# Adaptive-norm transformer block with attention, gated recurrence and routed experts

A Trainium2 kernel in Tile, and a series of changes to it. Each change is traced through the code, then its result is given.

The kernel keeps 256 tokens as two tiles of 128 partitions, normalises them, and multiplies by weights streamed by DMA into the "ring" slots, with both operands of the first columns' products split into a high and a low float32r part for three matmuls. `first_columns` works through the input features in groups: `features(g)` fills `hr` and `hl` from the transposed input `yT`, `column(g, c)` accumulates a pair of "acc" PSUM tiles, and `add` collects the partial sums in `z`. The modulation vectors are computed on VectorE by `ada`, one column of `mod` per fetched weight tile, and the generators `attention` and `hgrn` are stepped between the later columns. After `merge` and `project`, the experts gather tokens with one-hot matmuls, run their products and scatter the results back. Semaphores and slots follow from the tile accesses, and a slot passes to the next tile of its tag once its last reader is done.

## The inputs

The reference program's inputs, by name, type and shape:

~~~text
x: float32 [1, 256, 2048]
c: float32 [1, 2048]
positions: int32 [1, 256]
w_ada: float32 [1, 2048, 12288]
b_ada: float32 [1, 12288]
g_norm1: float32 [1, 2048]
w_in: float32 [1, 2048, 10312]
g_head: float32 [1, 8, 128]
hg_lower_bounds: float32 [2, 1024]
w_attn_up: float32 [1, 1024, 2048]
w_hgrn_up: float32 [1, 1024, 2048]
w_out: float32 [1, 2048, 2048]
g_norm2: float32 [1, 2048]
w_router_group: float32 [1, 2048, 4]
b_router_group: float32 [1, 4]
w_router_expert: float32 [1, 2048, 32]
b_router_expert: float32 [1, 32]
w_exp_gate: float32 [1, 32, 2048, 512]
w_exp_up: float32 [1, 32, 2048, 512]
w_exp_down: float32 [1, 32, 512, 2048]
g_final: float32 [2048]
~~~

## The kernel

This version passes the check below. Parts that the changes do not touch are left out, as marked.

~~~python
from contextlib import ExitStack
import numpy as np
import concourse.bass as bass
from concourse import mybir
F32 = mybir.dt.float32
F32R = mybir.dt.float32r
I32 = mybir.dt.int32
AF = mybir.ActivationFunctionType
OP = mybir.AluOpType
AX = mybir.AxisListType
PSUM = bass.MemoryType.PSUM
D = 2048
S = 256
KT = D // 128
EPS = 1e-6
ATT_SCALE = 128 ** -0.5
IDX_SCALE = 512 ** -0.5
TOPK = 64
NEG = -1.0e30
LOWEST = -3.0e38
TAKEN = -3.3e38
C_HQ, C_HF, C_HI, C_HOG, C_GA, C_GH = 2120, 3144, 4168, 5192, 6216, 8264
N_EXP, CAP, FF = 32, 64, 512
FIRST_GROUPS = ((0, 1), (1, 3), (4, 5), (9, 7))
FIRST_STEPS, PRODUCT_STEPS = 2, 1
ADA_SKIP = 9
SH1, SC1, GT1, SH2, SC2, GT2 = range(6)
ADA_ORDER = [(part, j) for part in (SC2, SH2, GT1, GT2) for j in range(KT)]
OUT_CHUNKS = tuple((512 * i, 512) for i in range(4))
GATE2_ROWS = ((), (), (0, 1), (2, 3))
FIRST_COLS = [(0, 512), (512, 512), (1024, 512), (1536, 292), (1828, 292), (2120, 512), (2632, 512),
              (C_HF, 512), (C_HI, 512), (C_HF + 512, 512), (C_HI + 512, 512)]
GATHERS = (2, 2) + (4,) * 7
DOWN_CHUNKS = OUT_CHUNKS
LAST_CHUNKS = DOWN_CHUNKS[:3] + ((1536, 256), (1792, 256))
R2, XG = 6, 18
RING, T2 = 5, 18
def _two_pi():
    parts, rest = [], 2 * np.pi
    for _ in range(2):
        m, e = np.frexp(rest)
        p = float(np.ldexp(np.floor(m * 4096), e - 12))
        parts.append(p)
        rest -= p
    return parts + [float(np.float32(rest))]
TWO_PI = _two_pi()
K_ID, K_IOTA, K_KEEP = 0, 128, 192
K_U, K_V, K_SU, K_NC, K_INV, K_CH, K_N = 192, 320, 448, 576, 704, 800, 802
def constants():
    k = np.zeros((128, K_N), np.float32)
    i = np.arange(128)
    same = (i[:, None] // 64) == (i[None, :] // 64)
    k[:, K_ID:K_ID + 128] = np.eye(128)
    k[:, K_U:K_U + 128] = same & (i[:, None] <= i[None, :])
    k[:, K_V:K_V + 128] = same & (i[:, None] > i[None, :])
    k[:, K_SU:K_SU + 128] = i[:, None] < i[None, :]
    k[:, K_NC:K_NC + 128] = i[None, :] > i[:, None]
    for c0, dim in ((K_INV, 128), (K_INV + 64, 64)):
        k[:, c0:c0 + dim // 2] = np.power(np.float32(10000.0), -np.arange(0, dim, 2, dtype=np.float32) / np.float32(dim))
    k[:, K_IOTA:K_IOTA + 64] = np.arange(64)
    k[:, K_CH] = i < 64
    k[:, K_CH + 1] = i >= 64
    return k
def pieces(j0, nk):
    n = -(-nk // 4)
    for i in range(n):
        a, b = nk * i // n, nk * (i + 1) // n
        yield j0 + a, b - a
def _blocks():
    for j0, nk in FIRST_GROUPS:
        for c0, n in FIRST_COLS:
            for j, m in pieces(j0, nk):
                yield "w_in", j, m, c0, n
    taken = {c0 for c0, _ in FIRST_COLS}
    for c0 in range(C_HF, C_GH + D, 512):
# ... lines 76 to 82 left out
PLACES = {}
# ... lines 84 to 87 left out
def packed(arrays):
    out = {n: np.empty(size, np.float32) for n, size in _end.items()}
    for (name, j, c, n), (_, off, shape) in PLACES.items():
        m = shape[1]
        w = arrays[name][0, 128 * j:128 * (j + m), c:c + n].reshape(m, 128, n)
        out[name][off:off + 128 * m * n] = w.transpose(1, 0, 2).reshape(-1)
    out["w_ada"] = np.ascontiguousarray(arrays["w_ada"][0].T)
    for name in ("w_exp_gate", "w_exp_up"):
        out[name] = np.ascontiguousarray(arrays[name][0].reshape(N_EXP, 4, 4, 128, FF).transpose(0, 1, 3, 2, 4))
    out["w_exp_down"] = np.ascontiguousarray(
        arrays["w_exp_down"][0].reshape(N_EXP, 4, 128, 4, 512).transpose(0, 3, 2, 1, 4))
    return out
class Block:
    def __init__(self, nc, tc, a):
        self.nc, self.tc, self.a = nc, tc, a
        with ExitStack() as ctx:
            self.ctx = ctx
            self.cst = ctx.enter_context(tc.tile_pool(name="cst", bufs=1))
            self.big = ctx.enter_context(tc.tile_pool(name="big", bufs=1))
            self.psum = ctx.enter_context(tc.tile_pool(name="ps", bufs=1, space=PSUM))
            self.n = 0
            self.sec = "a"
            with tc.tile_pool(name="dense", bufs=1, reuse_waits="tile") as self.dn:
                self.prepare()
                self.side = [self.attention(), self.hgrn()]
                self.first_columns()
                self.middle_columns()
                self.merge()
                self.project()
            with tc.tile_pool(name="moe", bufs=1, reuse_waits="tile") as self.moe:
                self.experts()
    def name(self, s):
        self.n += 1
        return f"{self.sec}_{s}{self.n}"
    def t8(self, shape, dt=F32):
        return self.big.tile(shape, dt, name=self.name("t8"), tag="t8", bufs=8)
    def t2(self, shape, dt=F32, tag="t2"):
        return self.dn.tile(shape, dt, name=self.name("t2"), tag=tag, bufs=T2)
    def t1(self, shape, dt=F32):
        return self.dn.tile(shape, dt, name=self.name("t1"), tag="t1", bufs=6)
    def sm(self, shape, dt=F32):
        n = int(np.prod(shape[1:]))
        return self.dn.tile(shape, dt, name=self.name("sm"), tag="sm" if n <= 32 else "smm", bufs=40 if n <= 32 else 8)
    def keep(self, shape, dt=F32):
        return self.cst.tile(shape, dt, name=self.name("c"))
    def keepd(self, shape, dt=F32):
        return self.dn.tile(shape, dt, name=self.name("d"))
    def step(self, n=1):
        sec = self.sec
        for _ in range(n):
            while self.side:
                try:
                    next(self.side[0])
                    break
                except StopIteration:
                    self.side.pop(0)
        self.sec = sec
    def acc(self):
        return self.psum.tile([128, 512], F32, name=self.name("acc"), tag="acc", bufs=4)
    def misc(self):
        return self.psum.tile([128, 512], F32, name=self.name("ps"), tag="misc", bufs=4)
    def unit(self, key):
        array, off, shape = PLACES[key]
        t = self.big.tile(shape, F32, name=self.name("u"), tag="ring", bufs=RING)
        n = int(np.prod(shape[1:]))
        self.nc.sync.dma_start(t.rearrange("p a b -> p (a b)"),
                               self.a[array][off:off + 128 * n].rearrange("(p n) -> p n", n=n))
        return t
    def rsqrt(self, v, n):
        nc = self.nc
        sh = self.sm([128, 32], I32)
        nc.vector.tensor_scalar(sh[:, :n], v.bitcast(I32), 1, None, op0=OP.logical_shift_right)
        yi = self.sm([128, 32], I32)
        nc.vector.tensor_scalar(yi[:, :n], sh[:, :n], -1.0, float(0x5F3759DF), op0=OP.mult, op1=OP.add)
        y = yi.bitcast(F32)[:, :n]
        t, u = self.sm([128, 32]), self.sm([128, 32])
        for third in (True, False):
            nc.vector.tensor_mul(t[:, :n], y, v)
            nc.vector.tensor_mul(t[:, :n], t[:, :n], y)
            if third:
                nc.vector.tensor_scalar(t[:, :n], t[:, :n], -1.0, 1.0, op0=OP.mult, op1=OP.add)
                nc.vector.tensor_scalar(u[:, :n], t[:, :n], 0.375, 0.5, op0=OP.mult, op1=OP.add)
                nc.vector.tensor_mul(t[:, :n], t[:, :n], u[:, :n])
                nc.vector.scalar_tensor_tensor(y, t[:, :n], 1.0, y, op0=OP.add, op1=OP.mult)
            else:
                nc.vector.tensor_scalar(t[:, :n], t[:, :n], -0.5, 1.5, op0=OP.mult, op1=OP.add)
                nc.vector.tensor_mul(y, y, t[:, :n])
        return y
    def mean_eps(self, ss, n):
        v = self.sm([128, 32])
        self.nc.vector.tensor_scalar(v[:, :ss.shape[-1]], ss, 1.0 / n, EPS, op0=OP.mult, op1=OP.add)
        return v[:, :ss.shape[-1]]
    def split_psum(self, ps, hi, lo, scale=1.0):
        nc = self.nc
        nc.scalar.activation(hi, ps, AF.Copy, scale=scale)
        if scale == 1.0:
            nc.vector.tensor_sub(lo, ps, hi.bitcast(F32))
        else:
            nc.vector.scalar_tensor_tensor(lo, ps, scale, hi.bitcast(F32), op0=OP.mult, op1=OP.subtract)
    def split_w(self, raw, n):
        nc = self.nc
        m = raw.shape[1]
        hi = self.dn.tile([128, m, n], F32R, name=self.name("wr"), tag="wr", bufs=3)
        lo = self.dn.tile([128, m, n], F32R, name=self.name("wl"), tag="wl", bufs=3)
        nc.scalar.activation(hi, raw, AF.Copy)
        nc.vector.tensor_sub(lo, raw, hi.bitcast(F32))
        return hi, lo
# ... lines 195 to 208 left out
    def three(self, out, lr, ll, hi, lo, start, stop):
        mm = self.nc.tensor.matmul
        mm(out, lr, hi, start=start, stop=False)
        mm(out, lr, lo, start=False, stop=False)
        mm(out, ll, hi, start=False, stop=stop)
    def prepare(self):
# ... lines 215 to 218 left out
        kd = self.keepd([128, K_N - K_KEEP])
        self.ca = self.keepd([128, D])
        nc.sync.dma_start(self.ca, a["c"].to_broadcast([128, D]))
        nc.sync.dma_start(k, a["consts"][:, 0:K_KEEP])
        self.xt = []
        for t in range(2):
            x = self.t8([128, D])
            nc.sync.dma_start(x, a["x"][0, t * 128:(t + 1) * 128, :])
            self.xt.append(x)
        rows = self.dn.tile([128, 128], F32, name="rows")
        nc.scalar.dma_start(rows[0:96], a["b_ada"].rearrange("o (r f) -> (o r) f", f=128))
        nc.scalar.dma_start(rows[96:112], a["g_norm1"].rearrange("o (r f) -> (o r) f", f=128))
        nc.scalar.dma_start(rows[112:128], a["g_norm2"].rearrange("o (r f) -> (o r) f", f=128))
        q.dma_start(kd, a["consts"][:, K_KEEP:])
        grow = self.dn.tile([16, 128], F32, name="grow")
        q.dma_start(grow, a["g_final"].rearrange("(r f) -> r f", f=128))
        self.k, self.grow = k, grow
        self.ident = k[:, K_ID:K_ID + 128]
        self.U, self.V, self.SU, self.NC = [kd[:, i - K_KEEP:i - K_KEEP + 128] for i in (K_U, K_V, K_SU, K_NC)]
        self.inv = kd[:, K_INV - K_KEEP:K_INV - K_KEEP + 96]
        self.half = kd[:, K_CH - K_KEEP:K_CH - K_KEEP + 2]
        posi = self.keepd([128, 2], I32)
        q.dma_start(posi, a["positions"].rearrange("o (t p) -> (o p) t", p=128))
        self.posi = posi
        ones = self.keep([128, 128])
        nc.vector.memset(ones, 1.0)
        self.ones = ones
        nc.scalar.activation(self.ca, self.ca, AF.Silu)
        self.mod = [self.keep([128, 16]) if part in (SH2, SC2) else self.keepd([128, 16]) for part in range(6)]
        self.ada_i, self.ada_call = 0, 0
        cols = self.keep([128, 128])
        ps = self.misc()
        nc.tensor.transpose(ps[:, :128], rows, self.ident)
        nc.vector.tensor_copy(cols, ps[:, :128])
        self.cols = cols
        self.bsc = self.keepd([128, 32])
        nc.vector.tensor_scalar(self.bsc[:, :16], cols[:, 16:32], 1.0, None, op0=OP.add)
        nc.vector.tensor_scalar(self.bsc[:, 16:], cols[:, 64:80], 1.0, None, op0=OP.add)
    def first_norm(self):
        nc = self.nc
        self.yT = [self.t8([128, 8, 256]) for _ in range(2)]
        s1 = self.sm([128, 2])
        ss = self.sm([128, 4])
        scr = self.misc()
        for c in range(4):
            nc.scalar.activation(scr, self.xt[0][:, c * 512:(c + 1) * 512], AF.Square, accum_out=ss[:, c:c + 1])
        nc.vector.tensor_tensor_reduce(self.yT[1].rearrange("p a b -> p (a b)"), self.xt[1], self.xt[1], 1.0, 0.0, OP.mult,
                                       OP.add, s1[:, 1:2])
        nc.vector.tensor_reduce(s1[:, 0:1], ss, axis=AX.X, op=OP.add)
        r = self.rsqrt(self.mean_eps(s1, D), 2)
        dg = []
        for t in range(2):
            dg.append(self.t1([128, 128]))
            nc.scalar.activation(dg[t], self.ident, AF.Copy, scale=r[:, t:t + 1])
        for g in range(4):
            for t in range(2):
                ps = self.misc()
                for i in range(4):
                    j = 4 * g + i
                    nc.tensor.matmul(ps[:, i * 128:(i + 1) * 128], self.xt[t][:, j * 128:(j + 1) * 128], dg[t],
                                     start=True, stop=True)
                nc.scalar.activation(self.yT[g // 2][:, (g % 2) * 4:(g % 2) * 4 + 4, t * 128:(t + 1) * 128],
                                     ps.rearrange("p (i q) -> p i q", i=4), AF.Copy)
    def lower_bounds(self):
        self.sec = "lb"
        nc, a = self.nc, self.a
        lb = []
        for r in range(2):
            x = self.keepd([8, 128])
            nc.sync.dma_start(x, a["hg_lower_bounds"][r:r + 1, :].rearrange("o (h d) -> (o h) d", d=128))
            lb.append(x)
        mx = self.t1([8, 128])
        nc.vector.tensor_max(mx, lb[0], lb[1])
        for x in lb:
            nc.vector.tensor_sub(x, x, mx)
            nc.scalar.activation(x, x, AF.Exp)
        nc.vector.tensor_add(mx, lb[0], lb[1])
        nc.vector.reciprocal(mx, mx)
        nc.vector.tensor_mul(mx, mx, lb[0])
        nc.vector.tensor_scalar(lb[0], mx, 0.5, 0.5, op0=OP.mult, op1=OP.add)
        nc.vector.tensor_scalar(lb[1], mx, -0.5, 0.5, op0=OP.mult, op1=OP.add)
        ps = self.misc()
        for i in range(2):
            nc.tensor.transpose(ps[:, 8 * i:8 * i + 8], lb[i], self.ident[:8, :8])
        self.lbc = self.keepd([128, 16])
        nc.vector.tensor_copy(self.lbc, ps[:, 0:16])
        ps = self.misc()
        nc.tensor.transpose(ps[:, :16], self.grow, self.ident[:16, :16])
        self.gfin = self.keep([128, 16])
        nc.vector.tensor_copy(self.gfin, ps[:, :16])
    def ada(self, part, j):
        w = self.big.tile([128, D], F32, name=self.name("u"), tag="ring", bufs=RING)
        r = 128 * (KT * part + j)
        self.nc.sync.dma_start(w, self.a["w_ada"][r:r + 128, :])
        return lambda: self.nc.vector.tensor_tensor_reduce(w, w, self.ca, 1.0, 0.0, OP.mult, OP.add, self.mod[part][:, j:j + 1])
    def next_ada(self):
        self.ada_call += 1
        if self.ada_i < len(ADA_ORDER) and self.ada_call % ADA_SKIP:
            self.ada(*ADA_ORDER[self.ada_i])()
            self.ada_i += 1
    def gate_rows(self, part, b, out):
        nc = self.nc
        f = slice(4 * b, 4 * b + 4)
        col = self.sm([128, 4])
        nc.vector.tensor_add(col, self.mod[part][:, f], self.cols[:, KT * part:KT * part + KT][:, f])
        dg = self.t2([128, 512])
        for i in range(4):
            nc.scalar.activation(dg[:, i * 128:(i + 1) * 128], self.ident, AF.Copy, scale=col[:, i:i + 1])
        ps = self.misc()
        nc.tensor.matmul(ps, self.ones, dg, start=True, stop=True)
        nc.scalar.activation(out, ps, AF.Copy)
    def first_columns(self):
        self.sec = "first"
        nc, a = self.nc, self.a
        cols = FIRST_COLS
        z = [[None] * len(cols) for _ in range(2)]
        self.og = [[None] * 2 for _ in range(2)]
        self.f = [[None] * 2 for _ in range(2)]
        self.v = [[None] * 2 for _ in range(2)]
        groups = FIRST_GROUPS
        last = len(groups) - 1
        todo = [[(part, j) for j in range(j0, j0 + nk) for part in (SC1, SH1)] for j0, nk in groups]
        def features(g):
            j0, nk = groups[g]
            f = slice(j0, j0 + nk)
            G = self.sm([128, nk, 2])
            nc.vector.tensor_add(G[:, :, 0], self.mod[SC1][:, f], self.bsc[:, f])
            nc.vector.tensor_mul(G[:, :, 0], G[:, :, 0], self.cols[:, 96 + j0:96 + j0 + nk])
            nc.vector.tensor_add(G[:, :, 1], self.mod[SH1][:, f], self.cols[:, f])
            rest = []
            for i in range(nk):
                j = j0 + i
                h = self.t1([128, 256])
                hr, hl = self.hr[j // 8][:, j % 8, :], self.hl[j // 8][:, j % 8, :]
                nc.scalar.activation(h, self.yT[j // 8][:, j % 8, :], AF.Identity, scale=G[:, i, 0:1], bias=G[:, i, 1:2])
                nc.scalar.activation(hr, h, AF.Copy)
                rest.append((hl, h, hr))
            for hl, h, hr in rest:
                nc.vector.tensor_sub(hl, h, hr.bitcast(F32))
        def column(g, c):
            (j0, nk), (c0, n) = groups[g], cols[c]
            acc = [self.acc(), self.acc()]
            for u0, m in pieces(j0, nk):
                raw = self.unit(("w_in", u0, c0, n))
                for q in range(0, m, 2):
                    hi, lo = self.split_w(raw[:, q:min(q + 2, m), :], n)
                    for jj in range(min(2, m - q)):
                        j = u0 + q + jj
                        for t in range(2):
                            lr, ll = self.left_h(j, t)
                            self.three(acc[t][:, :n], lr, ll, hi[:, jj, :], lo[:, jj, :], j == j0, j == j0 + nk - 1)
            return acc
        def add(g, c, acc):
            c0, n = cols[c]
            for t in range(2):
                if g == 0:
                    if c >= 7:
                        z[t][c] = zh[t][:, c - 7, :]
                    elif n == 512:
                        z[t][c] = self.t2([128, 512])
                    else:
                        z[t][c] = self.zi[t][:, c0 - 1536:c0 - 1536 + n]
                    nc.scalar.activation(z[t][c], acc[t][:, :n], AF.Copy)
                else:
                    nc.vector.tensor_add(z[t][c], z[t][c], acc[t][:, :n])
        with self.tc.manual_schedule():
            blocks = [self.ada(*block) for block in todo[0]]
            self.first_norm()
            self.hr = [self.t8([128, 8, 256], F32R) for _ in range(2)]
            self.hl = [self.t8([128, 8, 256], F32R) for _ in range(2)]
            self.zi = [self.dn.tile([128, 584], F32, name=self.name("zi"), tag="zi", bufs=2) for _ in range(2)]
            zh = [self.t8([128, 4, 512]) for _ in range(2)]
            for sums in blocks:
                sums()
            features(0)
            before, blocks = None, []
            for g in range(last):
                ahead, k = todo[g + 1], len(cols) - 2
                for c in range(len(cols)):
                    acc = column(g, c)
                    fetched = [self.ada(*block) for block in ahead[len(ahead) * c // k:len(ahead) * (c + 1) // k]]
                    for sums in blocks:
                        sums()
                    blocks = fetched
                    if before:
                        add(*before)
                    if c == len(cols) - 1:
                        features(g + 1)
                    before = g, c, acc
            add(*before)
        self.zq = [z[t][0:2] for t in range(2)]
        self.zkv = [z[t][2] for t in range(2)]
        self.ziq = [self.zi[t][:, 0:512] for t in range(2)]
        self.zik = [self.zi[t][:, 512:584] for t in range(2)]
        self.sq = [z[t][5:7] for t in range(2)]
        for c in range(len(cols)):
            add(last, c, column(last, c))
            if 5 <= c <= 6:
                for t in range(2):
                    self.gate2(z[t][c], z[t][c], self.t2([128, 512]))
            if c > 4:
                self.step(FIRST_STEPS)
            if c == 0:
                self.lower_bounds()
                self.router_weights()
            if c in (7, 9):
                self.forget(c // 9, [z[t][c] for t in range(2)])
            if c in (8, 10):
                for t in range(2):
                    self.v[t][c // 10] = z[t][c]
    def forget(self, hh, z):
        nc = self.nc
        AB = []
        for i in range(2):
            ps = self.misc()
            self.spread(self.lbc[:, 8 * i + 4 * hh:8 * i + 4 * hh + 4], ps)
            x = self.t2([128, 512])
            nc.scalar.activation(x, ps, AF.Copy)
            AB.append(x)
        A, B = AB
        for t in range(2):
            f = z[t]
            nc.scalar.activation(f, f, AF.Tanh, scale=0.5)
            nc.vector.tensor_mul(f, f, B)
            nc.vector.tensor_add(f, f, A)
            self.f[t][hh] = f
    def left_h(self, j, t):
        s = slice(t * 128, (t + 1) * 128)
        return self.hr[j // 8][:, j % 8, s], self.hl[j // 8][:, j % 8, s]
    def rope_tables(self):
# ... lines 449 to 451 left out
        for t in range(2):
            pf = self.sm([128, 1])
            nc.vector.tensor_copy(pf, self.posi[:, t:t + 1])
            ang = self.t1([128, 96])
# ... lines 456 to 487 left out
    def attention(self):
# ... lines 489 to 522 left out
        for t in range(2):
            nk = 128 * (t + 1)
            w = self.sm([128, 8])
            nc.vector.tensor_scalar(w, self.zik[t][:, 64:72], float(np.float32(IDX_SCALE)), None, op0=OP.mult)
            sc = self.t1([128, 256])
            for h in range(8):
# ... lines 529 to 534 left out
                if h == 0:
                    nc.vector.tensor_scalar(sc[:, :nk], r[:, :nk], w[:, 0:1], None, op0=OP.mult)
                else:
                    nc.vector.scalar_tensor_tensor(sc[:, :nk], r[:, :nk], w[:, h:h + 1], sc[:, :nk], op0=OP.mult, op1=OP.add)
            yield
# ... lines 540 to 542 left out
            for r in range(TOPK // 8):
                m8 = self.sm([128, 8])
                nc.vector.max(m8, sc[:, :nk])
                nc.vector.match_replace(sc[:, :nk], m8, sc[:, :nk], TAKEN)
# ... lines 547 to 562 left out
        for t in range(2):
            nk = 128 * (t + 1)
            for g in range(2):
# ... lines 566 to 572 left out
                P = []
                for i2 in range(2):
# ... lines 575 to 581 left out
                    L = self.t2([128, 2, 256])
                    for i in range(2):
                        nc.vector.scalar_tensor_tensor(L[:, i, :nk], v[:, i, :], float(np.float32(ATT_SCALE)), bias[t],
                                                       op0=OP.mult, op1=OP.add)
                    mx = self.sm([128, 2])
                    nc.vector.tensor_reduce(mx, L[:, :, :nk], axis=AX.X, op=OP.max, negate=True)
                    sm = self.sm([128, 2])
                    for i in range(2):
                        nc.scalar.activation(L[:, i, :nk], L[:, i, :nk], AF.Exp, bias=mx[:, i:i + 1], accum_out=sm[:, i:i + 1])
                    nc.vector.reciprocal(sm, sm)
                    for i in range(2):
                        nc.scalar.activation(L[:, i, :nk], L[:, i, :nk], AF.Copy, scale=sm[:, i:i + 1])
                    P.append(L)
                yield
# ... lines 596 to 609 left out
    def dense_columns(self, c0):
        ps = [self.acc(), self.acc()]
        self.product("w_in", KT, c0, 512, self.left_h, ps)
        return ps
    def gate2(self, dst, ps, tmp):
        self.nc.scalar.activation(tmp, ps, AF.Tanh, scale=0.5)
        self.nc.vector.scalar_tensor_tensor(dst, tmp, 1.0, ps, op0=OP.add, op1=OP.mult)
    def middle_columns(self):
        self.sec = "hcol"
        nc, a = self.nc, self.a
        self.hog_columns()
        self.gates()
        while self.side:
            self.step()
# ... lines 624 to 637 left out
    def heads(self, x):
        return x.rearrange("p (h d) -> p h d", d=128)
    def hgrn(self):
# ... lines 641 to 652 left out
        for hh in range(2):
            for t in range(2):
# ... lines 655 to 666 left out
                qd, kd, ke = self.t2([128, 512]), self.t2([128, 512]), self.t2([128, 512])
                dec = self.sm([128, 4, 2])
                nc.scalar.activation(qd, cum, AF.Exp)
                nc.scalar.activation(kd, cum, AF.Exp, scale=-1.0)
# ... lines 671 to 677 left out
                T = []
# ... lines 679 to 697 left out
                for c in range(2):
# ... lines 699 to 711 left out
                    if st is None:
                        nc.vector.tensor_copy(new, self.heads(up))
                    else:
                        for h in range(4):
                            nc.vector.scalar_tensor_tensor(new[:, h, :], st[:, h, :], dec[:, h, c:c + 1],
# ... lines 717 to 722 left out
                s2 = self.t1([128, 128])
                ss = self.sm([128, 4])
                for h in range(4):
                    nc.scalar.activation(s2, on[:, h, :], AF.Square, accum_out=ss[:, h:h + 1])
# ... lines 727 to 742 left out
    def spread(self, col, ps):
        nc = self.nc
        dg = self.t2([128, 512])
        for i in range(4):
            nc.vector.tensor_scalar(dg[:, i * 128:(i + 1) * 128], self.ident, col[:, i:i + 1], None, op0=OP.mult)
        nc.tensor.matmul(ps, self.ones, dg, start=True, stop=True)
    def gates(self):
        self.sec = "gate"
        self.sig = [[None] * 8 for _ in range(2)]
        for c in range(8):
            ps = self.dense_columns(C_GA + 512 * c)
            for t in range(2):
                g = self.t2([128, 512])
                self.nc.scalar.activation(g, ps[t], AF.Tanh, scale=0.5)
                self.sig[t][c] = g
    def left_of(self, pair):
        def left(j, t):
            s = slice(t * 128, (t + 1) * 128)
            return pair[0][:, j, s], pair[1][:, j, s]
        return left
    def left_m(self, j, t):
        s = slice(t * 128, (t + 1) * 128)
        return self.mT[j // 8][0][:, j % 8, s], self.mT[j // 8][1][:, j % 8, s]
# ... lines 766 to 786 left out
    def router_weights(self):
        nc, a = self.nc, self.a
        q = nc.sync
        wr = self.keepd([128, KT, 36])
        q.dma_start(wr[:, :, 0:4], a["w_router_group"][0].rearrange("(j p) e -> p j e", p=128))
        q.dma_start(wr[:, :, 4:36], a["w_router_expert"][0].rearrange("(j p) e -> p j e", p=128))
        br = self.keepd([128, 36])
        q.dma_start(br[:, 0:4], a["b_router_group"].to_broadcast([128, 4]))
        q.dma_start(br[:, 4:36], a["b_router_expert"].to_broadcast([128, 32]))
        self.wr, self.br = wr, br
        self.rev = self.keepd([128, 8])
        nc.vector.tensor_scalar(self.rev, self.k[:, K_IOTA:K_IOTA + 8], -1.0, 8.0, op0=OP.mult, op1=OP.add)
    def router_bias(self):
        nc = self.nc
        sh2, G2 = self.mod[SH2], self.mod[SC2]
        nc.vector.tensor_add(sh2, sh2, self.cols[:, KT * SH2:KT * SH2 + KT])
        nc.vector.tensor_add(G2, G2, self.bsc[:, KT:2 * KT])
        nc.vector.tensor_mul(G2, G2, self.cols[:, 112:128])
        tr = self.sm([128, 36])
        nc.vector.tensor_scalar(tr, self.wr[:, 0, :], sh2[:, 0:1], None, op0=OP.mult)
        for j in range(1, KT):
# ... lines 808 to 812 left out
    def project(self):
# ... lines 814 to 818 left out
        chunks = OUT_CHUNKS
        ss = [self.sm([128, len(chunks)]) for _ in range(2)]
        rt = self.misc()
        for c, (c0, n) in enumerate(chunks):
# ... lines 823 to 839 left out
            for t in range(2):
# ... lines 841 to 844 left out
                if t:
                    nc.vector.tensor_copy(xT, tp[:, :n])
                else:
                    nc.scalar.activation(xT, tp[:, :n], AF.Copy)
                for i in range(n // 128):
                    nc.tensor.matmul(rt[:, 64 * t:64 * t + 36], xT[:, i * 128:(i + 1) * 128], self.wr[:, c0 // 128 + i, :],
                                     start=c == 0 and i == 0 and t == 0, stop=c == len(chunks) - 1 and i == n // 128 - 1,
                                     skip_group_check=True)
        rstd = self.keep([128, 2])
        v = self.sm([128, 2])
        for t in range(2):
            nc.vector.tensor_reduce(v[:, t:t + 1], ss[t], axis=AX.X, op=OP.add)
        r = self.rsqrt(self.mean_eps(v, D), 2)
        nc.vector.tensor_copy(rstd, r)
        self.rstd = rstd
        assert self.ada_i == len(ADA_ORDER)
        self.xs = [[self.t8([128, D], F32R) for _ in range(2)] for _ in range(2)]
        for c in range(4):
# ... lines 863 to 866 left out
    def route(self, rt):
        self.sec = "route"
        nc = self.nc
        V = nc.vector
        T = lambda n, m: self.sm([128, n, m])
# ... lines 872 to 876 left out
        def first(v, r, n):
            mx, eq, m = T(r, 1), T(r, n), T(r, 1)
            V.tensor_reduce(mx, v, axis=AX.X, op=OP.max)
            V.tensor_tensor(eq, v, mx.to_broadcast([128, r, n]), op=OP.is_equal)
            V.tensor_mul(eq, eq, self.rev[:, None, 0:n].to_broadcast([128, r, n]))
            V.tensor_reduce(m, eq, axis=AX.X, op=OP.max)
            V.tensor_tensor(eq, eq, m.to_broadcast([128, r, n]), op=OP.is_equal)
            return mx, eq
# ... lines 885 to 922 left out
        V.tensor_scalar(self.over, self.pos, float(CAP) - 0.5, None, op0=OP.is_gt)
        cnt = self.sm([128, 1])
        V.tensor_reduce(cnt, self.over.rearrange("p t e -> p (t e)"), axis=AX.X, op=OP.add)
        V.tensor_mul(self.over, self.over, self.comb)
# ... lines 927 to 935 left out
    def room(self, shape):
        tag, pool = self.ring_order[self.ring_i % len(self.ring_order)]
        self.ring_i += 1
        bufs = {"ring": RING, "t8": 8, "ring2": R2}[tag]
        return pool.tile(shape, F32, name=self.name("u"), tag=tag, bufs=bufs)
    def slot(self, src, shape):
        t = self.room(shape)
        if shape[2] == 512:
            self.nc.sync.dma_start(t.rearrange("p j f -> p (j f)"), src.rearrange("p j f -> p (j f)"))
        else:
            self.nc.sync.dma_start(t, src)
        return t
    def mt(self, shape, tag, bufs, dt=F32):
        return self.moe.tile(shape, dt, name=self.name(tag), tag=tag, bufs=bufs)
    def experts(self):
        self.sec = "moe"
        nc, a = self.nc, self.a
        self.ring_i = 0
        self.ring_order = [("ring", self.big)] * RING + [("t8", self.big)] * 1 + [("ring2", self.moe)] * R2
        self.z = self.x2
        self.we = wg, wu, wd = a["w_exp_gate"], a["w_exp_up"], a["w_exp_down"]
# ... lines 957 to 961 left out
        def places(g):
            P[g] = self.places(sum(GATHERS[:g]), GATHERS[g])
            xg[g] = []
        def block(e, u):
            g, i = group[e]
            if u == 0:
                gu[e] = self.acc()
            w = [self.slot(w[e, u], [128, 4, FF]) for w in (wg, wu)]
            if g == 0:
                self.gather(P[g], xg[g], 4 * u + 4)
            for jj in range(4):
                j = 4 * u + jj
                for k in range(2):
                    nc.tensor.matmul(gu[e][64 * k:64 * k + 64, :], xg[g][j][:, CAP * i:CAP * i + CAP], w[k][:, jj, :],
                                     start=j == 0, stop=j == KT - 1, skip_group_check=True)
        last = N_EXP - 2
        waiting = None
        with self.tc.manual_schedule():
            places(0)
            for e0 in range(0, N_EXP, 2):
                e1 = e0 + 1
                g, i = group[e1]
                more = i == GATHERS[g] - 1 and g + 1 < len(GATHERS)
                for u in range(1 if e0 else 0, 4):
                    block(e0, u)
                    if u == 1 and waiting:
                        self.scatter(*waiting)
# ... lines 989 to 992 left out
                for u in range(4):
                    block(e1, u)
                    if u == 0:
                        hT[e0] = self.hidden(gs)
# ... lines 997 to 1004 left out
                if e0 == last:
                    self.prepare_finish()
                else:
                    block(e0 + 2, 0)
                h = hT.pop(e0), hT.pop(e1)
                for c0, n in LAST_CHUNKS if e0 == last else DOWN_CHUNKS:
                    ys = self.down(h, cw, e0, c0, n)
                    if waiting:
# ... lines 1013 to 1017 left out
    def places(self, first, n):
        iota = self.k[:, K_IOTA:K_IOTA + CAP]
        P = []
        for t in range(2):
            p = self.mt([128, n, CAP], "P", 4, F32R)
            for i in range(n):
                e = first + i
                self.nc.vector.tensor_scalar(p[:, i, :], iota, self.pos[:, t, e:e + 1], None, op0=OP.is_equal)
            P.append(p.rearrange("p e s -> p (e s)"))
        return P
    def products_out(self, gu):
        gs = self.mt([128, FF], "gu", 2)
        self.nc.vector.tensor_copy(gs, gu)
        return gs
    def hidden(self, gs):
        nc = self.nc
        ps = self.misc()
        for f in range(4):
            nc.tensor.transpose(ps[:, f * 128:(f + 1) * 128], gs[:, f * 128:(f + 1) * 128], self.ident)
        v = ps.rearrange("p (f s) -> p f s", f=4)
        si = self.mt([128, 4, CAP], "si", 2)
        nc.scalar.activation(si, v[:, :, 0:CAP], AF.Silu)
        h = self.mt([128, 4, CAP], "hT", 4)
        nc.vector.tensor_mul(h, si, v[:, :, CAP:2 * CAP])
        return h
    def weighted_places(self, e0):
        iota = self.k[:, K_IOTA:K_IOTA + CAP]
        Pc = []
        for t in range(2):
            p = self.mt([128, 2, CAP], "Pc", 4)
            for i in range(2):
                self.nc.vector.tensor_scalar(p[:, i, :], iota, self.pos[:, t, e0 + i:e0 + i + 1],
                                             self.comb[:, t, e0 + i:e0 + i + 1], op0=OP.is_equal, op1=OP.mult)
            Pc.append(p)
        return Pc
    def turned_places(self, Pc):
        nc = self.nc
        ps = self.misc()
        for t in range(2):
            nc.tensor.transpose(ps[:, t * 128:(t + 1) * 128], Pc[t].rearrange("p e s -> p (e s)"), self.ident)
        sc = self.mt([128, 256], "S", 2, F32R)
        nc.vector.tensor_scalar(sc, ps[:, 0:256], 0.0, None, op0=OP.is_gt)
        scr = self.mt([128, 256], "Sw", 2)
        cw = self.mt([128, 1], "cw", 2)
        nc.scalar.activation(scr, ps[:, 0:256], AF.Copy, accum_out=cw)
        return sc, cw
# ... lines 1064 to 1078 left out
    def overflow(self, wg, wu, wd, gt2):
        nc, tc = self.nc, self.tc
        V = nc.vector
        mm = nc.tensor.matmul
        n = nc.values_load(self.flag[0:1, 0:1], min_val=0, max_val=2 * S)
        with tc.If(n > 0):
            P = []
# ... lines 1086 to 1091 left out
            room = [self.room([128, 8, 256]) for _ in range(2)]
            self.ring_i, self.ring_order = 0, [("ring2", self.moe)] * R2
            xg = self.gather(P, [], KT, [room[j // 8][:, j % 8, :] for j in range(KT)])
            with tc.For_i(0, N_EXP, 1) as e:
# ... lines 1096 to 1129 left out
    def gather(self, P, xg, upto, room=None):
        nc = self.nc
        n = P[0].shape[-1]
        while len(xg) < upto:
            j = len(xg)
            ps = self.misc()
            for t in range(2):
                for i in range(2):
                    nc.tensor.matmul(ps[:, 0:n], self.xs[t][i][:, j * 128:(j + 1) * 128], P[t], start=t == 0 and i == 0,
                                     stop=t == 1 and i == 1)
            x = room[j] if room else self.mt([128, n], "xg", XG)
            nc.scalar.activation(x, ps[:, 0:n], AF.Identity, scale=self.mod[SC2][:, j:j + 1], bias=self.mod[SH2][:, j:j + 1])
            xg.append(x)
        return xg
    def scatter(self, sc, ys, c0, n, e0):
        s = slice(c0, c0 + n)
        for t in range(2):
            ps = self.misc()
            for i in range(2):
                self.nc.tensor.matmul(ps[:, :n], sc[:, t * 128:(t + 1) * 128], ys[i], start=i == 0, stop=i == 1)
            self.nc.vector.tensor_add(self.z[t][:, s], self.z[t][:, s], ps[:, :n])
        if e0 == N_EXP - 2:
            self.scale_columns(c0, n)
    def rows_of(self, col):
        dg = self.mt([128, 512], "ys", 2)
        for i in range(4):
            self.nc.vector.tensor_scalar(dg[:, i * 128:(i + 1) * 128], self.ident, col[:, i:i + 1], None, op0=OP.mult)
        ps = self.acc()
        self.nc.tensor.matmul(ps, self.ones, dg, start=True, stop=True)
        return ps
    def prepare_finish(self):
        nc = self.nc
        self.zg = [self.big.tile([128, D], F32, name=self.name("zg"), tag="ring", bufs=RING) for _ in range(2)]
        self.ring_i, self.ring_order = 0, [("ring", self.big)] * 2 + [("ring2", self.moe)] * R2
        self.ss = [self.mt([128, len(LAST_CHUNKS)], "ss", 2) for _ in range(2)]
        self.gf = []
        for c in range(4):
            ps = self.rows_of(self.gfin[:, 4 * c:4 * c + 4])
            for i in range(2):
                x = self.mt([128, 256], "xg", XG)
                nc.scalar.activation(x, ps[:, 256 * i:256 * i + 256], AF.Copy)
                self.gf.append(x)
    def scale_columns(self, c0, n):
        nc = self.nc
        c = [c for c, _ in LAST_CHUNKS].index(c0)
        for t in range(2):
            scr = self.mt([128, n], "ys", 2)
            nc.scalar.activation(scr, self.z[t][:, c0:c0 + n], AF.Square, accum_out=self.ss[t][:, c:c + 1])
        for t in range(2):
            for b in range(c0, c0 + n, 256):
                nc.vector.tensor_mul(self.zg[t][:, b:b + 256], self.z[t][:, b:b + 256], self.gf[b // 256])
    def finish(self):
        self.sec = "fin"
        nc, a = self.nc, self.a
        V = nc.vector
# ... lines 1185 to 1187 left out
        self.sm = lambda shape, dt=F32: self.moe.tile(shape, dt, name=self.name("sm"), tag="sm", bufs=8)
# ... lines 1189 to 1195 left out
def body(nc, tc, a):
    Block(nc, tc, a)
_INS = ["x", "c", "positions", "w_ada", "b_ada", "g_norm1", "w_in", "g_head", "hg_lower_bounds", "w_attn_up", "w_hgrn_up",
        "w_out", "g_norm2", "w_router_group", "b_router_group", "w_router_expert", "b_router_expert",
        "w_exp_gate", "w_exp_up", "w_exp_down", "g_final"]
def kernel(**inputs):
    import concourse.bacc as bacc
    import concourse.tile as tile
    from concourse.bass_utils import run_bass_kernel_spmd
    nc = bacc.Bacc("TRN2", target_bir_lowering=False, num_devices=1)
# ... lines 1206 to 1208 left out
    a = {n: nc.dram_tensor(n, v.shape, mybir.dt.from_np(v.dtype), kind="ExternalInput").ap() for n, v in arrays.items()}
    a["out"] = nc.dram_tensor("out", (1, S, D), F32, kind="ExternalOutput").ap()
    with tile.TileContext(nc) as tc:
        body(nc, tc, a)
    r = run_bass_kernel_spmd(nc, [arrays], core_ids=[0])
    return r.results[0]["out"]
~~~

## The check

Each version is built for the chip and then run in the instruction-level simulator with its race detector on. The run must end, and the outputs must be finite and agree with the reference within bounds. A version can fail by a data race (a PSUM bank conflict among them), a semaphore race, a deadlock, NaN or inf, wrong values, a read of memory that it has not written, or a refusal by the build. The simulator fills memory that was never written with NaN and refuses most reads of bytes that still belong to an earlier tile. Tile gives a tile its slot at its first write; tiles of one tag take their slots in the order in which the code first writes them, while other ready work may be reordered; a deadlock over slots is found when the kernel is built.

## Change 1, to the kernel above

~~~diff
--- before.py
+++ after.py
@@ -21,7 +21,7 @@
 TAKEN = -3.3e38
 C_HQ, C_HF, C_HI, C_HOG, C_GA, C_GH = 2120, 3144, 4168, 5192, 6216, 8264
 N_EXP, CAP, FF = 32, 64, 512
-FIRST_GROUPS = ((0, 1), (1, 3), (4, 5), (9, 7))
+FIRST_GROUPS = ((0, 2), (2, 3), (5, 4), (9, 4), (13, 3))
 FIRST_STEPS, PRODUCT_STEPS = 2, 1
 ADA_SKIP = 9
 SH1, SC1, GT1, SH2, SC2, GT2 = range(6)
@@ -254,7 +254,7 @@
         self.bsc = self.keepd([128, 32])
         nc.vector.tensor_scalar(self.bsc[:, :16], cols[:, 16:32], 1.0, None, op0=OP.add)
         nc.vector.tensor_scalar(self.bsc[:, 16:], cols[:, 64:80], 1.0, None, op0=OP.add)
-    def first_norm(self):
+    def first_norm(self, early):
         nc = self.nc
         self.yT = [self.t8([128, 8, 256]) for _ in range(2)]
         s1 = self.sm([128, 2])
@@ -271,6 +271,8 @@
             dg.append(self.t1([128, 128]))
             nc.scalar.activation(dg[t], self.ident, AF.Copy, scale=r[:, t:t + 1])
         for g in range(4):
+            if g == 1:
+                early()
             for t in range(2):
                 ps = self.misc()
                 for i in range(4):
@@ -383,25 +385,24 @@
                     nc.vector.tensor_add(z[t][c], z[t][c], acc[t][:, :n])
         with self.tc.manual_schedule():
             blocks = [self.ada(*block) for block in todo[0]]
-            self.first_norm()
+            def early():
+                for sums in blocks:
+                    sums()
+                features(0)
             self.hr = [self.t8([128, 8, 256], F32R) for _ in range(2)]
             self.hl = [self.t8([128, 8, 256], F32R) for _ in range(2)]
             self.zi = [self.dn.tile([128, 584], F32, name=self.name("zi"), tag="zi", bufs=2) for _ in range(2)]
             zh = [self.t8([128, 4, 512]) for _ in range(2)]
-            for sums in blocks:
-                sums()
-            features(0)
-            before, blocks = None, []
+            self.first_norm(early)
+            before = None
             for g in range(last):
-                ahead, k = todo[g + 1], len(cols) - 2
+                ahead, k = todo[g + 1], len(cols) - 1
                 for c in range(len(cols)):
                     acc = column(g, c)
-                    fetched = [self.ada(*block) for block in ahead[len(ahead) * c // k:len(ahead) * (c + 1) // k]]
-                    for sums in blocks:
-                        sums()
-                    blocks = fetched
                     if before:
                         add(*before)
+                    for block in ahead[len(ahead) * c // k:len(ahead) * (c + 1) // k]:
+                        self.ada(*block)()
                     if c == len(cols) - 1:
                         features(g + 1)
                     before = g, c, acc
~~~

The change splits the first columns into five feature groups, calls `features(0)` from inside `first_norm` through `early`, and sums every later `ada` block right after its fetch. Two things are to be checked: whether "t8" slots are free in the new first-write order of `yT`, `hr`, `hl` and `zh`, and whether `yT[0]` is complete for columns 0 and 1 when `early` runs.

"t8" has `bufs=8`, and ten tiles ask for it in this stage: two each of `xt`, `yT`, `hr`, `hl` and `zh`. The `tile()` calls of `hr`, `hl` and `zh` now precede those of `yT`, but slots follow first writes. After `xt` come `yT[1]`, as output of `tensor_tensor_reduce`, `yT[0]` in the `g == 0` pass, then `hr[0]` and `hl[0]` in `features(0)`: six. `add` for columns 7 and up of group 0 writes both `zh`: eight. `hr[1]` and `hl[1]` are first written for block 8, by `features(2)` of group `(5, 4)`. Every printed read of `xt` lies in `first_norm`, and none needs `hr[1]` or `hl[1]`, so those two slots come free.

`early()` stands at the top of pass `g == 1`. Pass 0 has written blocks 0 to 3 of `yT[0]` for both values of `t`, all 256 tokens; `features(0)` reads blocks 0 and 1. Its `mod` columns come from four sums issued just before it, whose four fetched tiles fit `RING` at 5. Its two `h` tiles join the two `dg` tiles that the later passes still read, four of the six "t1" slots.

Verdict: it passes the check.

Result: the version passed the check.

## Change 2, on top of change 1

~~~diff
--- before.py
+++ after.py
@@ -21,7 +21,7 @@
 TAKEN = -3.3e38
 C_HQ, C_HF, C_HI, C_HOG, C_GA, C_GH = 2120, 3144, 4168, 5192, 6216, 8264
 N_EXP, CAP, FF = 32, 64, 512
-FIRST_GROUPS = ((0, 2), (2, 3), (5, 4), (9, 4), (13, 3))
+FIRST_GROUPS = ((0, 1), (1, 3), (4, 5), (9, 7))
 FIRST_STEPS, PRODUCT_STEPS = 2, 1
 ADA_SKIP = 9
 SH1, SC1, GT1, SH2, SC2, GT2 = range(6)
~~~

The change restores the four feature groups of 1, 3, 5 and 7 blocks while keeping `early` and the sums that directly follow each fetch. Two things are to be checked: whether the seven `h` tiles of the last `features` call can pass through six "t1" slots, and whether the slices with `k = len(cols) - 1` fill every `mod` column before `features(g + 1)` reads it.

`features(3)` serves `(9, 7)`: its loop writes seven `h` tiles from "t1", which has `bufs=6`, and leaves each `tensor_sub` to the second loop over `rest`. ScalarE fills six `h` tiles and their `hr` copies, then waits for a slot for the seventh. The first `h` is last read by `nc.vector.tensor_sub(hl, h, hr.bitcast(F32))`, which needs that `h` and its `hr`, both written by then, and writes into `hl[1]`, which has had its slot since block 8 in `features(2)`. The Trainium skill's architecture page gives each engine its own instruction stream, so this VectorE instruction is not queued behind the waiting activation. It runs, frees a slot, and the seventh `h` is written. The kernel above sends the same seven blocks through the same loops of `features` and passes.

`k` is 10, and `ahead` holds 6, 10 and 14 entries for the groups of 3, 5 and 7 blocks. The upper bound of each slice is the lower bound of the next; at `c` 9 it equals `len(ahead)`, and at `c` 10 the slice is empty. `features(g + 1)` stands at `c` 10, behind all these sums. For group 0, `early` issues both sums before `features(0)`, which reads block 0 of `yT[0]`, written in pass `g == 0`.

Verdict: it passes the check.

Result: the version passed the check.

## Change 3, on top of change 1

~~~diff
--- before.py
+++ after.py
@@ -271,8 +271,6 @@
             dg.append(self.t1([128, 128]))
             nc.scalar.activation(dg[t], self.ident, AF.Copy, scale=r[:, t:t + 1])
         for g in range(4):
-            if g == 1:
-                early()
             for t in range(2):
                 ps = self.misc()
                 for i in range(4):
~~~

The change removes the call of `early` from the loop over `g` in `first_norm`, leaving the parameter and the function's definition in place. Two things are to be checked: whether the `mod[SC1]` and `mod[SH1]` columns of the first group are still summed from the fetched `ada` tiles, and whether `hr` and `hl` hold blocks 0 and 1 before `column(0, c)` reads them.

`blocks` holds four closures, for `SC1` and `SH1` of blocks 0 and 1. `self.ada` issues the DMA when it is called, but the `tensor_tensor_reduce` sits in the lambda it returns, and only `early` calls those lambdas. `first_norm(early)` receives the function and no line of it calls it any more. So columns 0 and 1 of `mod[SC1]` and `mod[SH1]` are never summed. Their reader here, `features(0)`, is also inside `early`, so this gap is not itself read.

`features` is what writes `hr` and `hl`. The calls left are `features(g + 1)` for `g` 0 to 3, which cover blocks 2 to 15, and the first of them stands at the last column of group 0. Before it, `column(0, 0)` takes the single piece `(0, 2)`, and `left_h(0, 0)` returns `hr[0][:, 0, 0:128]` as `lr`. The first product of `three`, `mm(out, lr, hi, start=start, stop=False)`, reads that slice as its stationary operand. No instruction has written it, so the matmul reads unwritten memory.

Verdict: it reads memory that it has not written, or goes out of bounds.

Result: the version read memory that it had not written, or went out of bounds.

~~~text
RuntimeError: Attempt to read data for sbuf tensor first_t821_111 (id: 27) accessed memory that's uninitialized
~~~
